# A change to a kernel

A Trainium2 kernel in raw Bass. Each change is traced through the code before it is run; then its result is given, and at the end why.

## The inputs

From the reference program:

~~~python
D_MODEL = 1024
BATCH = 1
SEQ = 256
DEPTH = 1
PLE_DIM = 256
MOBA_HEADS = 8
MOBA_HEAD_DIM = 64
MOBA_BLOCK = 256
MOBA_TOPK = 3
MOBA_Q_CHUNK = 32
ROPE_THETA = 500000.0
PARTIAL_ROT = MOBA_HEAD_DIM // 4
MOBA_W = MOBA_HEADS * MOBA_HEAD_DIM
MLA_HEADS = 8
MLA_Q_LORA = 512
MLA_KV_LORA = 256
MLA_NOPE = 64
MLA_ROPE = 32
MLA_V = 64
MLA_QK = MLA_NOPE + MLA_ROPE
MLA_ROPE_THETA = 10000.0
ATTN_Q_BLOCK = 128
PEER_HEADS = 8
PEER_N_KEYS = 128
PEER_N_EXPERTS = PEER_N_KEYS * PEER_N_KEYS
PEER_KEY_DIM = 256
PEER_TOPK = 16
PEER_TOKEN_CHUNK = 128
N_BRANCH = 2
IN_SPLITS = [MOBA_W, 2 * MOBA_W, 3 * MOBA_W, 3 * MOBA_W + MLA_Q_LORA,
             3 * MOBA_W + MLA_Q_LORA + MLA_KV_LORA,
             3 * MOBA_W + MLA_Q_LORA + MLA_KV_LORA + MLA_ROPE,
             3 * MOBA_W + MLA_Q_LORA + MLA_KV_LORA + MLA_ROPE + D_MODEL]
IN_COLS = 3 * MOBA_W + MLA_Q_LORA + MLA_KV_LORA + MLA_ROPE + N_BRANCH * D_MODEL
DEEPNORM_ALPHA = (2.0 * DEPTH) ** 0.25
NEG_INF = -1e30
def setup_inputs(seed: int = 0) -> dict:
    key = jax.random.key(seed)
    ks = jax.random.split(key, 24)
    f32 = jnp.float32
    L, D = DEPTH, D_MODEL
    def nrm(k, shape, scale):
        return jax.random.normal(k, shape, f32) * scale
    return {
        "x": nrm(ks[0], (BATCH, SEQ, D), 1.0),
        "p": nrm(ks[1], (DEPTH, BATCH, SEQ, PLE_DIM), 1.0),
        "w_in": nrm(ks[2], (L, D, IN_COLS), D ** -0.5),
        "b_gates": nrm(ks[3], (L, N_BRANCH, D), 0.02),
        "mla_q_norm": 1.0 + nrm(ks[4], (L, MLA_Q_LORA), 0.02),
        "w_q_up": nrm(ks[5], (L, MLA_Q_LORA, MLA_HEADS * MLA_QK), MLA_Q_LORA ** -0.5),
        "mla_kv_norm": 1.0 + nrm(ks[6], (L, MLA_KV_LORA), 0.02),
        "w_kv_up": nrm(ks[7], (L, MLA_KV_LORA, MLA_HEADS * (MLA_NOPE + MLA_V)), MLA_KV_LORA ** -0.5),
        "w_branch_moba": nrm(ks[8], (L, MOBA_W, D), MOBA_W ** -0.5),
        "w_branch_mla": nrm(ks[9], (L, MLA_HEADS * MLA_V, D), (MLA_HEADS * MLA_V) ** -0.5),
        "w_out": nrm(ks[10], (L, D, D), D ** -0.5 * DEEPNORM_BETA),
        "ln1_g": 1.0 + nrm(ks[11], (L, D), 0.02),
        "ln1_b": nrm(ks[12], (L, D), 0.02),
        "peer_w_q": nrm(ks[13], (L, D, PEER_HEADS * PEER_KEY_DIM), D ** -0.5),
        "peer_sub_keys": nrm(ks[14], (L, PEER_HEADS, 2, PEER_N_KEYS, PEER_KEY_DIM // 2), (PEER_KEY_DIM // 2) ** -0.5),
        "peer_u": nrm(ks[15], (L, PEER_N_EXPERTS, D), D ** -0.5),
        "peer_v": nrm(ks[16], (L, PEER_N_EXPERTS, D), DEEPNORM_BETA),
        "w_ple_proj": nrm(ks[17], (L, PLE_DIM, D), PLE_DIM ** -0.5 * DEEPNORM_BETA),
        "w_ple_gate": nrm(ks[18], (L, D, D), D ** -0.5),
        "b_ple_gate": nrm(ks[19], (L, D), 0.02),
        "ln2_g": 1.0 + nrm(ks[20], (L, D), 0.02),
        "ln2_b": nrm(ks[21], (L, D), 0.02),
    }
def setup_inputs(seed=0):
    import zlib
    import numpy as np
    out = dict(_drawn_inputs(seed))
    spreads = {}
    factors = {'b_gates': 8.0,
     'mla_q_norm': 7.383,
     'mla_kv_norm': 5.68,
     'b_ple_gate': 30.446,
     'ln2_g': 8.792,
     'ln2_b': 8.126}
    for name, (base, spread) in spreads.items():
        noise = np.random.default_rng([zlib.crc32(name.encode()), seed]).standard_normal(out[name].shape)
        drawn = base * np.exp(spread * noise) if base else spread * noise
        out[name] = __import__('jax').numpy.asarray(drawn.astype(out[name].dtype))
    for name, factor in factors.items():
        out[name] = (out[name] * factor).astype(out[name].dtype)
    return out
~~~

## The kernel

This version passes the check below. Parts that the changes do not touch are left out, as marked.

~~~python
from contextlib import ExitStack
import numpy as np
import concourse.bass as bass
from concourse import mybir
P = 128
D = 1024
T = 256
NT = T // P
KD = D // P
H = 8
DH = 64
ROT = DH // 4
QLORA, KVLORA, ROPE = 512, 256, 32
DQK = DH + ROPE
W = H * DH
Q0, K0, V0, CQ0, CKV0, KR0 = 0, W, 2 * W, 3 * W, 3 * W + QLORA, 3 * W + QLORA + KVLORA
TOK = KR0 + ROPE
IN_COLS = TOK + 2 * D
CHUNK = 256
PH = 8
NK = 128
DKH = 128
HP = 2 * PH
TK = 16
SLOTS = PH * TK
PLE = 256
OHT = 8
HEADS_AHEAD = 3
SIMS_AFTER = {3: 0, 8: 1, 12: 2}
FIRST = 4
SCORES_AHEAD = HEADS_AHEAD + 1
SLOTS_P = HEADS_AHEAD + 1
AHEAD = 20
ALPHA = 2.0 ** 0.25
LN_EPS, RMS_EPS = 1e-5, 1e-6
NEG = -1e30
LOWEST = -3.0e38
F32 = mybir.dt.float32
F32R = mybir.dt.float32r
U32 = mybir.dt.uint32
BF16 = mybir.dt.bfloat16
ALU = mybir.AluOpType
ACT = mybir.ActivationFunctionType
AX_X = mybir.AxisListType.X
C_ID, C_MASK, C_IOTA, C_ROPE = 0, P, P + T, 2 * P + T
ROPE_W = 2 * ROT + 2 * ROPE
C_COLS = C_ROPE + NT * ROPE_W
B_GATE, B_QN, B_KVN = 0, 2 * KD, 2 * KD + QLORA // P
B_COLS = B_KVN + KVLORA // P
KB = 1024
class Banks:
    def __init__(self, ctx, nc, psum, order):
        self.psum = psum
        self.full = [ctx.enter_context(nc.semaphore(f"bank_full{b}")) for b in range(8)]
        self.drained = [ctx.enter_context(nc.semaphore(f"bank_drained{b}")) for b in range(8)]
        self.order = order
        self.at = {name: g for g, name in enumerate(order)}
    def fill(self, pe, name):
        g = self.at[name]
        if g >= 8:
            pe.wait_ge(self.drained[g % 8], g // 8)
        return self.psum[g % 8]
    def filled(self, name, last):
        last.then_inc(self.full[self.at[name] % 8], 1)
    def read(self, eng, name):
        g = self.at[name]
        eng.wait_ge(self.full[g % 8], g // 8 + 1)
        return self.psum[g % 8]
    def drain(self, name, last):
        last.then_inc(self.drained[self.at[name] % 8], 1)
    def await_drained(self, eng, name):
        g = self.at[name]
        eng.wait_ge(self.drained[g % 8], g // 8 + 1)
class Steps:
    def __init__(self, ctx, nc, name):
        self.sem = ctx.enter_context(nc.semaphore(name))
        self.n = 0
    def done(self, ins):
        ins.then_inc(self.sem, 1)
        self.n += 1
    def wait(self, eng):
        eng.wait_ge(self.sem, self.n)
def over(eng, lo, hi, step, unroll=4):
    rounds = (hi - lo) // unroll
    if rounds:
        with eng.Fori(0, rounds) as i:
            for r in range(unroll):
                step(i * unroll + (lo + r), lo + r)
    for b in range(lo + rounds * unroll, hi):
        step(b, b)
def group_order():
    o = [("tok", c, n) for c in range(TOK_CHUNKS) for n in range(NT)]
    o += [("gate", j) for j in range(0, 4)]
    o += [("qT", n) for n in range(NT)] + [("kT", n) for n in range(NT)]
    o += [("gate", j) for j in range(4, 8)]
    o += [("cqT", n) for n in range(NT)] + [("ckvT", n) for n in range(NT)] + [("krT",)]
    o += [("gate", j) for j in range(8, 12)]
    o += [("qup", n, c) for n in range(NT) for c in range(2)]
    o += [("knT", g) for g in range(H // 2)]
    o += [("vm", n) for n in range(NT)]
    o += [("gate", j) for j in range(12, 16)]
    o += [("qmT", n, c) for n in range(NT) for c in range(2)]
    o += [("S", h) for h in range(SCORES_AHEAD)]
    for h in range(2 * H):
        o += [("PT", h)]
        if h + SCORES_AHEAD < 2 * H:
            o += [("S", h + SCORES_AHEAD)]
        o += [("Y", h)]
    o += [("br", c) for c in range(KD)]
    o += [("mix", n, c) for n in range(NT) for c in range(2)]
    o += [("hT", n, c) for n in range(NT) for c in range(2)]
    for hp in range(HP):
        o += [("pq", hp)]
        if hp in SIMS_AFTER:
            o += [("sim", n, SIMS_AFTER[hp]) for n in range(NT)]
    o += [("sim", n, 3) for n in range(NT)]
    o += [("slotT", w) for w in range(3)]
    return o
def memory(nc):
    m = {}
    base = -(-nc.sbuf_base // 32) * 32
    def put(name, shape, off, dt=F32):
        size = int(np.prod(shape[1:])) * (2 if dt == BF16 else 4)
        m[name] = nc.alloc_sbuf_tensor_at(name, shape, dt, offset=base + off)
        return off + -(-size // 32) * 32
# ... lines 126 to 131 left out
    o = put("sigT", [P, 2, KD, T], o)
    qk = o
    o = put("qT", [P, W // P, T], o)
    o = put("kT", [P, W // P, T], o)
# ... lines 136 to 141 left out
    o = put("w_kv_up", [P, KVLORA // P, H * 2 * DH], o)
    o = put("w_br", [P, 2, W // P, D], o)
    o = put("scratch", [P, QLORA + KVLORA + 2 * T], o)
    assert o <= 196 * KB, o
    w_up = (QLORA // P * H * DQK + KVLORA // P * H * 2 * DH) * 4
    attn = o - 4 * (QLORA + KVLORA + 2 * T) - 2 * W // P * D * 4 - w_up
    attn = put("probs", [P, SLOTS_P, NT, T], attn)
    put("probsT", [P, HEADS_AHEAD, 3, P], attn)
    put("xT", [P, KD, T], 180 * KB)
    m["qm"] = m["tok"]
    put("yT_hi", [P, 2, W // P, T], 0, F32R)
    put("yT_lo0", [P, W // P, T], 64 * KB, F32R)
    put("yT_lo1", [P, W // P, T], qk + 8 * KB, F32R)
    at = put("wb_hi", [P, 2, 2 * W // P, P], qk + 14 * KB, F32R)
    put("wb_lo", [P, 2, 2 * W // P, P], at, F32R)
    put("mergedT", [P, KD, T], qk)
    put("w_out", [P, KD, D], 16 * KB)
    put("x_tok", [P, NT, D], 48 * KB)
    put("ln1", [P, 2, D], 56 * KB)
    put("h", [P, NT, D], 196 * KB)
    o = put("consts", [P, C_COLS], 204 * KB)
    o = put("cols", [P, B_COLS], o)
    o = put("small", [P, 160], o)
    assert base + o <= nc.sbuf_usable_end, o
    put("G", [P, NK, T], 0)
    o = put("b_raw", [P, 2, KD, P], 8 * KB)
    o = put("subk", [P, HP, NK], o)
    o = put("pqT", [P, HP, T], o)
    o = put("sims", [P, NT, HP, NK], o)
    o = put("sims2", [P, 4, NK], o)
    assert o <= 64 * KB, o
    o = put("b_hi", [P, 4, KD, P], 64 * KB, F32R)
    o = put("b_lo", [P, 4, KD, P], o, F32R)
    assert o <= 128 * KB, o
    put("ahead", [P, AHEAD, T], 128 * KB)
    o = put("cand", [P, 2, TK * TK], 152 * KB)
    o = put("cand2", [P, 2, TK * TK], o)
    o = put("eq", [P, 2, SLOTS // 4, TK], o)
    o = put("topv", [P, NT, HP, TK], o)
    o = put("topi", [P, NT, HP, TK], o, U32)
    o = put("topf", [P, NT, HP, TK], o)
    o = put("best", [P, NT, PH, TK], o)
    o = put("bpos", [P, NT, PH, TK], o, U32)
    o = put("bab", [P, 2, SLOTS // 4], o, U32)
    o = put("babf", [P, 2, SLOTS // 4], o)
    o = put("slot", [P, 3, NT, SLOTS], o)
    o = put("ex", [P, NT, PH, TK], o)
    o = put("pstat", [P, 2, NT, PH], o)
    assert o <= 176 * KB, o
    assert AHEAD <= 20
    o = put("gateT", [P, T], 148 * KB)
    o = put("keys", [P, 2, T], o, BF16)
    o = put("iota_t", [P, NK, OHT], o, BF16)
    assert o == 152 * KB, o
    o = put("oh1_plain", [P, 2, NK, OHT], o, BF16)
    o = put("oh1", [P, 2, OHT, NK], o)
    o = put("oh2", [P, 2, OHT, NK], o)
    assert o <= 176 * KB, o
    put("oh2_plain", [P, 2, NK, OHT], 192 * KB, BF16)
    o = put("u_raw", [P, 2, KD, P], 128 * KB)
    o = put("u_hi", [P, 2, KD, P], o, F32R)
    o = put("u_lo", [P, 2, KD, P], o, F32R)
# ... lines 204 to 237 left out
def half_stats(nc, steps, st, z, c):
    steps.done(nc.vector.bn_stats(st[:, 6 * c:6 * c + 6], z[:, c * 512:(c + 1) * 512]))
# ... lines 240 to 254 left out
PAIRS = [(n, c) for n in range(NT) for c in range(2)]
HALVES = (slice(0, KD // 2), slice(KD // 2, KD))
QUP = ((0, 5 * DQK), (5 * DQK, H * DQK))
W_STARTS = list(range(0, KR0, CHUNK)) + list(range(TOK, IN_COLS, CHUNK))
W_WIDTHS = [CHUNK] * (KR0 // CHUNK - 1) + [CHUNK + ROPE] + [CHUNK] * (2 * D // CHUNK)
TOK_CHUNKS = KR0 // CHUNK
GPC = CHUNK // P
CQ_CHUNK = CQ0 // CHUNK
def front(nc, io, m, bank, block_in):
# ... lines 264 to 271 left out
    with ExitStack() as ctx:
        def sem(name):
            return ctx.enter_context(nc.semaphore(name))
        c_in, b_in = sem("consts_in"), sem("cols_in")
# ... lines 276 to 286 left out
        b_first_ok = sem("block_first_split")
        b_first_hi_ok, h_hi_ok = sem("block_first_hi"), sem("h_hi_ready")
# ... lines 289 to 296 left out
        merged_ok = Steps(ctx, nc, "merged_ready")
# ... lines 298 to 300 left out
        def _(sp):
            xT = io["xT"].rearrange("(k p) t -> p k t", p=P)
            w_in = io["w_in"].rearrange("(k p) c -> p k c", p=P)
            for i, half in enumerate(HALVES):
                sp.dma_start(m["xT"][:, half], xT[:, half]).then_inc(x_in[i], 16)
                sp.dma_start(m["w_raw"][:, 0, half, 0:CHUNK], w_in[:, half, 0:CHUNK]).then_inc(w_first_in[i], 16)
            for c in range(n_chunks):
                if c == 2:
                    sp.wait_ge(w_first_ok, 2)
                if c > 2:
                    sp.wait_ge(w_ok, c - 2)
                a, w = W_STARTS[c], W_WIDTHS[c]
                if c:
                    sp.dma_start(m["w_raw"][:, c % 2, :, 0:w], w_in[:, :, a:a + w]).then_inc(w_in_sem[c % 2], 16)
                if c == 1:
                    sp.dma_start(m["consts"][:], io["consts"]).then_inc(c_in, 16)
                    sp.dma_start(m["cols"][:], io["cols"]).then_inc(b_in, 16)
                if 4 <= c < 4 + QLORA // P:
                    k = c - 4
                    sp.dma_start(m["w_q_up"][:, k, :], io["w_q_up"][k * P:(k + 1) * P, :]).then_inc(wq_in, 16)
                if 11 <= c < 11 + KVLORA // P:
                    k = c - 11
                    sp.dma_start(m["w_kv_up"][:, k, :], io["w_kv_up"][k * P:(k + 1) * P, :]).then_inc(wkv_in, 16)
            for b, w in enumerate(("w_branch_moba", "w_branch_mla")):
                sp.dma_start(m["w_br"][:, b], io[w].rearrange("(k p) c -> p k c", p=P)).then_inc(wb_in, 16)
            for j in (13, 15):
                bank.read(sp, ("gate", j))
            sp.dma_start(m["w_out"][:], io["w_out"].rearrange("(k p) c -> p k c", p=P)).then_inc(wo_in, 16)
            sp.dma_start(m["x_tok"][:], io["x"].rearrange("(n p) d -> p n d", p=P)).then_inc(xt_in, 16)
            sp.dma_start(m["ln1"][:, 0, :], io["ln1_g"].partition_broadcast(P)).then_inc(ln_in, 16)
            sp.dma_start(m["ln1"][:, 1, :], io["ln1_b"].partition_broadcast(P)).then_inc(ln_in, 16)
            for b in range(FIRST + 2):
                if b >= 2:
                    sp.wait_ge(b_first_ok, b - 1)
                sp.dma_start(m["b_raw"][:, b % 2], io["peer_wqT"][b]).then_inc(block_in[b % 2], 16)
        @block.tensor
        def _(pe):
            def split_matmul(out, w, x, k, last):
                nc.tensor.matmul(out, w[0], x[0], start=(k == 0), stop=False)
                nc.tensor.matmul(out, w[0], x[1], start=False, stop=False)
                return nc.tensor.matmul(out, w[1], x[0], start=False, stop=last)
            def gate(j):
                c = TOK_CHUNKS + j // GPC
                if j % GPC == 0:
                    pe.wait_ge(w_ok, c)
                ps = bank.fill(pe, ("gate", j))
                cols = slice(j % GPC * P, (j % GPC + 1) * P)
                for k in range(KD):
                    last = split_matmul(ps[:, 0:T], [m[w][:, c % 2, k, cols] for w in ("wi_hi", "wi_lo")],
                                        [m[x][:, k, :] for x in ("x_hi", "x_lo")], k, k == KD - 1)
                bank.filled(("gate", j), last)
            def turn(name, blocks, width=P):
                ps = bank.fill(pe, name)
                for i, b in enumerate(blocks):
                    last = nc.tensor.transpose(ps[0:width, i * P:(i + 1) * P], b, ident)
                bank.filled(name, last)
# ... lines 357 to 398 left out
            KK = KVLORA // P
# ... lines 400 to 421 left out
            def operands(h):
                if h < H:
                    r = slice(DH * (h % 2), DH * (h % 2) + DH)
                    return m["qT"][r, h // 2, :], m["kT"][r, h // 2, :]
                return m["qmT"][0:DQK, h - H, :], m["kmT"][0:DQK, h - H, :]
# ... lines 427 to 442 left out
                bank.filled(("S", h), nc.tensor.matmul(ps[:, P:P + T], q[:, P:T], k[:, :], start=True, stop=True))
# ... lines 444 to 464 left out
            for c in range(KD):
                pe.wait_ge(wb_ok, c + 1)
                ps = bank.fill(pe, ("br", c))
                for b in range(2):
                    K = W // P
# ... lines 470 to 479 left out
                        last = nc.tensor.matmul(ps[:, :], m["mergedT"][:, k, n * P:(n + 1) * P],
                                                m["w_out"][:, k, c * 512:(c + 1) * 512],
                                                start=(k == 0), stop=(k == KD - 1))
# ... lines 483 to 488 left out
        def _(act):
            def copy_out(name, dst, src):
                bank.drain(name, nc.scalar.activation(dst, src(bank.read(act, name)), ACT.Copy))
            def w_hi(c):
                act.wait_ge(w_in_sem[c % 2], 16 * ((c + 1) // 2))
                if c >= 2:
                    used = c - 2
                    bank.read(act, ("tok", used, NT - 1) if used < TOK_CHUNKS
                              else ("gate", GPC * (used - TOK_CHUNKS) + GPC - 1))
                w = W_WIDTHS[c]
                nc.scalar.activation(m["wi_hi"][:, c % 2, :, 0:w], m["w_raw"][:, c % 2, :, 0:w],
                                     ACT.Copy).then_inc(w_hi_ok, 1)
            for i, half in enumerate(HALVES):
                act.wait_ge(x_in[i], 16)
                nc.scalar.activation(m["x_hi"][:, half], m["xT"][:, half], ACT.Copy).then_inc(x_hi_ok, 1)
                act.wait_ge(w_first_in[i], 16)
                nc.scalar.activation(m["wi_hi"][:, 0, half, 0:CHUNK], m["w_raw"][:, 0, half, 0:CHUNK], ACT.Copy).then_inc(w_first_hi_ok, 1)
            w_hi(1)
            for c in range(TOK_CHUNKS):
# ... lines 508 to 522 left out
            nc.scalar.activation(rs, ss, ACT.Sqrt).then_inc(root_ready, 1)
            act.wait_ge(b_in, 16)
            def gate(j):
                ps = bank.read(act, ("gate", j))
                bank.drain(("gate", j), nc.scalar.activation(m["sigT"][:, j // KD, j % KD, :], ps[:, 0:T], ACT.Sigmoid,
                                                             bias=m["cols"][:, B_GATE + j:B_GATE + j + 1]))
                c = TOK_CHUNKS + j // GPC + 2
                if j % GPC == GPC - 1 and c < n_chunks:
                    w_hi(c)
# ... lines 532 to 553 left out
            def expo(h):
                act.wait_ge(nmax.sem, h + 1)
                for n in range(NT):
                    w = (n + 1) * P
                    pr = m["probs"][:, h % SLOTS_P, n, 0:w]
                    last = nc.scalar.activation(pr, pr, ACT.Exp, bias=nmx[:, 2 * h + n:2 * h + n + 1],
                                                accum_out=den[:, 2 * h + n:2 * h + n + 1])
                last.then_inc(exped, 1)
            def y_hi(h):
                ps = bank.read(act, ("Y", h))
                r = slice(DH * (h % 2), DH * (h % 2) + DH)
                nc.scalar.activation(m["yT_hi"][r, h // H, h % H // 2, :], ps[0:DH, 0:T], ACT.Copy).then_inc(y_hi_ok, 1)
            def wb_hi(c):
                if c == 0:
                    act.wait_ge(wb_in, 32)
                    bank.read(act, ("S", 2 * H - 1))
                if c >= 2:
                    bank.read(act, ("br", c - 2))
                nc.scalar.activation(m["wb_hi"][:, c % 2].rearrange("p (b k) e -> p b k e", b=2),
                                     m["w_br"][:, :, :, c * P:(c + 1) * P], ACT.Copy).then_inc(wb_hi_ok, 1)
            expo(0)
            expo(1)
            for h in range(2 * H):
                if h + 2 < 2 * H:
                    expo(h + 2)
                else:
                    wb_hi(h + 2 - 2 * H)
                if h >= 2:
                    y_hi(h - 2)
                if h >= HEADS_AHEAD:
                    bank.read(act, ("Y", h - HEADS_AHEAD))
                copy_out(("PT", h), m["probsT"][:, h % HEADS_AHEAD].rearrange("p a b -> p (a b)"), lambda ps: ps[:, 0:3 * P])
            y_hi(2 * H - 2)
            y_hi(2 * H - 1)
            for c in range(2, KD):
                wb_hi(c)
            nc.scalar.activation(st[:, 17:18], ident[:, 0:1], ACT.Sqrt)
            bank.read(act, ("br", KD - 1))
            for b in range(FIRST):
                act.wait_ge(block_in[b % 2], 16 * (b // 2 + 1))
                nc.scalar.activation(m["b_hi"][:, b], m["b_raw"][:, b % 2], ACT.Copy).then_inc(b_first_hi_ok, 1)
            for n in range(NT):
                act.wait_ge(var_ok, n + 1)
                nc.scalar.activation(st[:, 15:16], st[:, 14:15], ACT.Sqrt).then_inc(std_ok, 1)
            for j, (n, c) in enumerate(PAIRS):
                ps = bank.read(act, ("hT", n, c))
                nc.scalar.activation(m["h_hi"][:, 4 * c:4 * c + 4, n * P:(n + 1) * P],
                                     ps[:, :].rearrange("p (k t) -> p k t", t=P), ACT.Copy).then_inc(h_hi_ok, 1)
        @block.vector
        def _(dve):
            tmp = [m["scratch"][:, QLORA + KVLORA + i * T:QLORA + KVLORA + (i + 1) * T] for i in range(2)]
            def table(n, rot):
                o = C_ROPE + n * ROPE_W + (0 if rot == ROT else 2 * ROT)
                return m["consts"][:, o:o + 2 * rot]
            def temps(heads, rot):
                return [x[:, 0:heads * rot].rearrange("p (h d) -> p h d", d=rot) for x in tmp]
            def w_lo(c):
                dve.wait_ge(w_hi_ok, c)
                w = W_WIDTHS[c]
                nc.vector.tensor_tensor(m["wi_lo"][:, c % 2, :, 0:w], m["w_raw"][:, c % 2, :, 0:w],
                                        m["wi_hi"][:, c % 2, :, 0:w].bitcast(F32), ALU.subtract).then_inc(w_ok, 1)
# ... lines 615 to 654 left out
            for _ in range(2):
                w_lo(next(chunks))
            dve.wait_ge(b_in, 16)
            for which, K, col in (("cqT", QLORA // P, B_QN), ("ckvT", KVLORA // P, B_KVN)):
                for n in range(NT):
# ... lines 660 to 685 left out
            def normalise(h):
                dve.wait_ge(exped, h + 1)
                dv.done(nc.vector.reciprocal(rden[:, 2 * h:2 * h + 2], den[:, 2 * h:2 * h + 2]))
                dv.wait(dve)
                for n in range(NT):
                    pr = m["probs"][:, h % SLOTS_P, n, 0:(n + 1) * P]
                    last = nc.vector.tensor_scalar(pr, pr, rden[:, 2 * h + n:2 * h + n + 1], None, ALU.mult)
                probs_ok.done(last)
            def keep_y(h):
                ps = bank.read(dve, ("Y", h))
                r = slice(DH * (h % 2), DH * (h % 2) + DH)
                dve.wait_ge(y_hi_ok, h + 1)
                bank.drain(("Y", h), nc.vector.tensor_tensor(
                    m[f"yT_lo{h // H}"][r, h % H // 2, :], ps[0:DH, 0:T],
                    m["yT_hi"][r, h // H, h % H // 2, :].bitcast(F32), ALU.subtract))
            def wb_lo(c):
                dve.wait_ge(wb_hi_ok, c + 1)
                nc.vector.tensor_tensor(m["wb_lo"][:, c % 2].rearrange("p (b k) e -> p b k e", b=2),
                                        m["w_br"][:, :, :, c * P:(c + 1) * P],
                                        m["wb_hi"][:, c % 2].bitcast(F32).rearrange("p (b k) e -> p b k e", b=2),
                                        ALU.subtract).then_inc(wb_ok, 1)
# ... lines 707 to 717 left out
            wb_lo(1)
            for j in range(2 * KD):
                bank.await_drained(dve, ("gate", j))
            for c in range(KD):
                ps = bank.read(dve, ("br", c))
                t = m["probs"][:, c % 2]
                bank.drain(("br", c), nc.vector.tensor_tensor(t, ps[:, :].rearrange("p (b t) -> p b t", b=2),
                                                              m["sigT"][:, :, c, :], ALU.mult))
                if c + 2 < KD:
                    wb_lo(c + 2)
                bank.await_drained(dve, ("br", c))
                merged_ok.done(nc.vector.tensor_tensor(m["mergedT"][:, c, :], t[:, 0, :], t[:, 1, :], ALU.add))
            merged_ok.wait(dve)
            for b in range(FIRST):
                dve.wait_ge(b_first_hi_ok, b + 1)
                nc.vector.tensor_tensor(m["b_lo"][:, b], m["b_raw"][:, b % 2], m["b_hi"][:, b].bitcast(F32),
                                        ALU.subtract).then_inc(b_first_ok, 1)
            dve.wait_ge(xt_in, 16)
            dve.wait_ge(ln_in, 32)
            for n in range(NT):
                z = m["x_tok"][:, n, :]
                for c in range(2):
                    ps = bank.read(dve, ("mix", n, c))
                    zc = z[:, c * 512:(c + 1) * 512]
                    bank.drain(("mix", n, c), nc.vector.scalar_tensor_tensor(
                        out=zc, in0=zc, scalar=ALPHA, in1=ps[:, :], op0=ALU.mult, op1=ALU.add))
                    bank.await_drained(dve, ("mix", n, c))
                    half_stats(nc, dv, st, z, c)
                layer_norm(nc, dve, dv, st, z, m["h"][:, n, :], m["ln1"][:, 0, :], m["ln1"][:, 1, :],
                           var_ok, std_ok, n, h_ok)
            for j, (n, c) in enumerate(PAIRS):
                dve.wait_ge(h_hi_ok, j + 1)
                ps = bank.read(dve, ("hT", n, c))
                t = slice(n * P, (n + 1) * P)
                bank.drain(("hT", n, c), nc.vector.tensor_tensor(
                    m["h_lo"][:, 4 * c:4 * c + 4, t], ps[:, :].rearrange("p (k t) -> p k t", t=P),
                    m["h_hi"][:, 4 * c:4 * c + 4, t].bitcast(F32), ALU.subtract))
def split_product(nc, out, w_hi, w_lo, x_hi, x_lo):
    for k in range(KD):
        nc.tensor.matmul(out, w_hi[:, k, :], x_hi[:, k, :], start=(k == 0), stop=False)
        nc.tensor.matmul(out, w_hi[:, k, :], x_lo[:, k, :], start=False, stop=False)
        last = nc.tensor.matmul(out, w_lo[:, k, :], x_hi[:, k, :], start=False, stop=(k == KD - 1))
    return last
def route(nc, io, m, bank, b_in, v_in):
    consts = m["consts"]
    ident, iota = consts[:, C_ID:C_ID + P], consts[:, C_IOTA:C_IOTA + NK]
    iota16 = consts[:, C_IOTA:C_IOTA + TK]
    GT = 4
    RINGS = 2
    RAW, RING = 2, 4
    BODY = RINGS * OHT
    BANKS = BODY // GT
    with ExitStack() as ctx:
        def sem(name):
            return ctx.enter_context(nc.semaphore(name))
        subk_in = sem("sub_keys_in")
        exp_ok = sem("gate_exp_ready")
        b_hi_ok = sem("block_hi_ready")
        b_ok = sem("block_split")
        b_done = sem("block_done")
        a_gelu = sem("ahead_gelu")
        oh1_ok = sem("onehot1_ready")
        oh_ready = sem("onehot_ready")
        g_full = sem("g_bank_full")
        g_free = sem("g_bank_free")
# ... lines 783 to 786 left out
        keys_ok = Steps(ctx, nc, "key_numbers_ready")
        block = ctx.enter_context(nc.Block())
        @block.sync
        def _(sp):
            def load(src, base):
                def step(b, s):
                    sp.wait_ge(b_ok, b + base + 1)
                    sp.dma_start(m["b_raw"][:, s % RAW], src[bass.ds(b, 1)].rearrange("o p k e -> (o p) k e")
                                 ).then_inc(b_in[s % RAW], 16)
                return step
            sp.dma_start(m["subk"][:], io["subkT"].rearrange("h d n -> d h n")).then_inc(subk_in, 16)
            over(sp, FIRST + RAW, HP, load(io["peer_wqT"], 0))
            over(sp, 0, AHEAD, load(io["uT"], HP))
            sp.wait_ge(oh1_ok, T // OHT + RINGS)
            sp.dma_start(m["v_raw"][:, 0], io["v"][0]).then_inc(v_in[0], 16)
        @block.gpsimd
        def _(pool):
            def split_lo(b, s):
                pool.wait_ge(b_hi_ok, b + 1)
                pool.wait_ge(b_done, b + 1)
                nc.gpsimd.tensor_tensor(m["b_lo"][:, s % RING], m["b_raw"][:, s % RAW],
                                        m["b_hi"][:, s % RING].bitcast(F32), ALU.subtract).then_inc(b_ok, 1)
            over(pool, FIRST, HP + AHEAD, split_lo)
        @block.tensor
        def _(pe):
            def product(b, s, out):
                if not (isinstance(b, int) and b < FIRST):
                    pe.wait_ge(b_ok, b + 1 + RAW)
                return split_product(nc, out, m["b_hi"][:, s % RING], m["b_lo"][:, s % RING], m["h_hi"], m["h_lo"])
            def similarities(c):
                if c == 0:
                    pe.wait_ge(subk_in, 16)
                for i in range(4):
                    bank.await_drained(pe, ("pq", 4 * c + i))
                for n in range(NT):
                    ps = bank.fill(pe, ("sim", n, c))
                    for i in range(4):
                        hp = 4 * c + i
                        last = nc.tensor.matmul(ps[:, i * NK:(i + 1) * NK], m["pqT"][:, hp, n * P:(n + 1) * P],
                                                m["subk"][:, hp, :], start=True, stop=True)
                    bank.filled(("sim", n, c), last)
            for hp in range(HP):
                bank.filled(("pq", hp), product(hp, hp, bank.fill(pe, ("pq", hp))[:, 0:T]))
                if hp in SIMS_AFTER:
                    similarities(SIMS_AFTER[hp])
            similarities(3)
            spare = [len(bank.order) + n for n in range(2)]
            for n in range(2):
                name = bank.order[spare[n] - 8]
                bank.await_drained(pe, name)
            def activations(b, s):
                pe.wait_ge(a_gelu, b + 1)
                product(b + HP, s, bank.psum[spare[s % 2] % 8][:, 0:T]).then_inc(b_done, 1)
            over(pe, 0, AHEAD, activations)
            pe.wait_ge(a_gelu, AHEAD + 2)
            for w in range(3):
                if w < 2:
                    pe.wait_ge(keys_ok.sem, 2)
                else:
                    pe.wait_ge(slot_ok.sem, 1)
                ps = bank.fill(pe, ("slotT", w))
                for n in range(NT):
                    last = nc.tensor.transpose(ps[:, n * P:(n + 1) * P], m["slot"][:, w, n, :], ident)
                bank.filled(("slotT", w), last)
            for w in range(3):
                bank.await_drained(pe, ("slotT", w))
            with pe.Fori(0, T // BODY) as i:
                for g in range(BANKS):
                    pe.wait_ge(g_free, i * BANKS + g + 1)
                    slot, t0 = g * GT // OHT, g * GT % OHT
                    if t0 == 0:
                        pe.wait_ge(oh1_ok, i * RINGS + RINGS + slot + 1)
                        pe.wait_ge(oh_ready, i * RINGS + RINGS + slot + 1)
                    for j in range(GT):
                        last = nc.tensor.matmul(bank.psum[g][:, j * NK:(j + 1) * NK], m["oh2"][:, slot, t0 + j, :],
                                                m["oh1"][:, slot, t0 + j, :], start=True, stop=True)
                    last.then_inc(g_full, 1)
        @block.scalar
        def _(act):
            act.sem_inc(b_hi_ok, FIRST)
            act.sem_inc(b_ok, RAW + FIRST)
            act.sem_inc(b_done, RING)
            act.sem_inc(a_gelu, 2)
            def split_hi(b, s):
                act.wait_ge(b_in[s % RAW], 16 * (b // 2 + 1) if isinstance(b, int) else b * 8 + (16 - 8 * (s % 2)))
                act.wait_ge(b_done, b + 1)
                nc.scalar.activation(m["b_hi"][:, s % RING], m["b_raw"][:, s % RAW], ACT.Copy).then_inc(b_hi_ok, 1)
            def keep_sims(c):
                for n in range(NT):
                    ps = bank.read(act, ("sim", n, c))
                    bank.drain(("sim", n, c), nc.scalar.activation(
                        m["sims"][:, n, 4 * c:4 * c + 4, :], ps[:, :].rearrange("p (i k) -> p i k", k=NK), ACT.Copy))
            LEAD = FIRST - 1
            for hp in range(HP):
                if hp:
                    split_hi(hp + LEAD, hp + LEAD)
                ps = bank.read(act, ("pq", hp))
                act.sem_inc(b_done, 1)
                bank.drain(("pq", hp), nc.scalar.activation(m["pqT"][:, hp, :], ps[:, 0:T], ACT.Copy))
                if hp in SIMS_AFTER:
                    keep_sims(SIMS_AFTER[hp])
            keep_sims(3)
            def gelu(b, s):
                act.wait_ge(b_done, b + HP + 1 + RING)
                nc.scalar.activation(m["ahead"][:, bass.ds(b, 1), :].rearrange("p o t -> p (o t)"),
                                     bank.psum[(len(bank.order) + s % 2) % 8][:, 0:T],
                                     ACT.Gelu).then_inc(a_gelu, 1)
            over(act, 0, AHEAD - LEAD, lambda b, s: (split_hi(b + HP + LEAD, s + LEAD), gelu(b, s)))
            for b in range(AHEAD - LEAD, AHEAD):
                gelu(b, b)
            nc.scalar.activation(m["small"][:, 156:157], ident[:, 0:1], ACT.Exp)
            act.wait_ge(exp_in.sem, 1)
            nc.scalar.activation(m["ex"][:], m["ex"][:], ACT.Exp).then_inc(exp_ok, 1)
            for w in range(3):
                bank.await_drained(act, ("slotT", w))
            act.sem_inc(g_free, BANKS)
            act.sem_inc(g_full, BANKS)
            act.sem_inc(oh1_ok, RINGS)
            act.sem_inc(oh_ready, RINGS)
            def widen(j, s):
                act.wait_ge(plain1_ok, j + 1)
                act.wait_ge(g_full, j * (OHT // GT) + OHT // GT)
                nc.scalar.activation(m["oh1"][:, s % RINGS], m["oh1_plain"][:, s % RINGS].rearrange("p k t -> p t k"),
                                     ACT.Copy).then_inc(oh1_ok, 1)
            def store(j, s):
                for g in range(OHT // GT):
                    act.wait_ge(g_full, j * (OHT // GT) + BANKS + g + 1)
                    nc.scalar.activation(m["G"][:, :, bass.ds(j * OHT + GT * g, GT)],
                                         bank.psum[(s % RINGS) * (OHT // GT) + g][:, :].rearrange("p (t i) -> p i t", t=GT),
                                         ACT.Copy).then_inc(g_free, 1)
            last = T // OHT - 1
            widen(0, 0)
            over(act, 0, last, lambda j, s: (widen(j + 1, s + 1), store(j, s)), unroll=RINGS)
            store(last, last)
# ... lines 921 to 1009 left out
def experts(nc, io, m, bank, v_in):
# ... lines 1011 to 1013 left out
    BANKS = 4
    RING = 2
    RAW_OVER = RING * KD * P // T
    HI_OVER = 2 * RAW_OVER
    with ExitStack() as ctx:
        def sem(name):
            return ctx.enter_context(nc.semaphore(name))
# ... lines 1021 to 1029 left out
        SLICES = 75
        SPLITS = SLICES + BANKS
        block = ctx.enter_context(nc.Block())
        def loads(b, s):
            return 16 * (b // 2 + 1) if isinstance(b, int) else b * 8 + (16 - 8 * (s % 2))
        @block.sync
        def _(sp):
            def load_v(b, s):
                sp.wait_ge(v_ok, b + 1)
                sp.dma_start(m["v_raw"][:, s % RING], io["v"][bass.ds(b, 1)].rearrange("o p d -> (o p) d")
                             ).then_inc(v_in[s % RING], 16)
            def load_u(b, s):
                sp.wait_ge(u_ok, b - AHEAD + 1)
                sp.dma_start(m["u_raw"][:, s % RING], io["uT"][bass.ds(b, 1)].rearrange("o p k e -> (o p) k e")
                             ).then_inc(u_in[s % RING], 16)
            def load(b, s):
                load_v(b, s)
                load_u(b + 1, s + 1)
            over(sp, 1, AHEAD - 1, load_v)
            sp.wait_ge(prod_ok, RAW_OVER)
            over(sp, AHEAD - 1, SLICES, load)
            w_g = io["w_ple_gate"].rearrange("(k p) c -> p k c", p=P)
            sp.sem_inc(gate_in, 16)
            with sp.Fori(0, KD) as i:
                for r in range(BANKS):
                    load(i * BANKS + (SLICES + r), SLICES + r)
                sp.wait_ge(gate_in, i * 16 + 16)
                sp.dma_start(m["w_g_raw"][:, bass.ds(i, 1), :], w_g[:, bass.ds(i, 1), :]).then_inc(gate_in, 16)
            after = SLICES + KD * BANKS
            over(sp, after, after + BANKS, load)
            sp.dma_start(m["w_ple_proj"][:], io["w_ple_proj"].rearrange("(k p) c -> p k c", p=P)).then_inc(tail_in, 16)
            sp.dma_start(m["pT"][:], io["pT"].rearrange("(k p) t -> p k t", p=P)).then_inc(tail_in, 16)
            over(sp, after + BANKS, NK - 1, load)
            for j, w in enumerate(("b_ple_gate", "ln2_g", "ln2_b")):
                sp.dma_start(m["rows"][:, j, :], io[w].partition_broadcast(P)).then_inc(tail_in, 16)
            load_v(NK - 1, NK - 1)
            sp.wait_ge(tail_in, 16 * 5)
        @block.tensor
        def _(pe):
            def activations(b, s):
                pe.wait_ge(u_ok, b - AHEAD + 1 + RING)
                pe.wait_ge(w_ok, b + 1)
                split_product(nc, acts[s % BANKS], m["u_hi"][:, s % RING], m["u_lo"][:, s % RING],
                              m["h_hi"], m["h_lo"]).then_inc(uh_done, 1)
            def values(b, s):
                pe.wait_ge(v_ok, b + 1 + RING)
                pe.wait_ge(w_ok, b + 1 + BANKS)
                first = isinstance(b, int) and b == 0
                v = s % RING
                for n in range(NT):
                    t = slice(n * P, (n + 1) * P)
                    for w, x, start in (("w_hi", "v_hi", first), ("w_hi", "v_lo", False), ("w_lo", "v_hi", False)):
                        for c in range(2):
                            last = nc.tensor.matmul(out[n][c][:, :], m[w][:, v, t], m[x][:, v, c * 512:(c + 1) * 512],
                                                    start=start, stop=False, skip_group_check=True)
                last.then_inc(wv_done, 1)
            for b in range(3):
                values(b, b)
            over(pe, 3, AHEAD - 1, values)
            over(pe, AHEAD - 1, NK - 1, lambda b, s: (activations(b + 1, s + 1), values(b, s)))
            values(NK - 1, NK - 1)
        @block.scalar
        def _(act):
            for free, depth in ((u_ok, RING), (v_ok, RING), (uh_done, RING), (wv_done, RING), (w_ok, BANKS)):
                act.sem_inc(free, depth)
            def u_hi(b, s):
                act.wait_ge(u_in[s % RING], loads(b - AHEAD, s))
                act.wait_ge(uh_done, b - AHEAD + 1)
                nc.scalar.activation(m["u_hi"][:, s % RING], m["u_raw"][:, s % RING], ACT.Copy).then_inc(u_hi_ok, 1)
            def gelu(b, s):
                act.wait_ge(uh_done, b - AHEAD + 1 + RING)
                nc.scalar.activation(acts[s % BANKS], acts[s % BANKS], ACT.Gelu).then_inc(gelu_ok, 1)
            def v_and_w_hi(b, s):
                act.wait_ge(v_in[s % RING], loads(b, s))
                act.wait_ge(wv_done, b + 1)
                nc.scalar.activation(m["v_hi"][:, s % RING], m["v_raw"][:, s % RING], ACT.Copy).then_inc(v_hi_ok, 1)
                act.wait_ge(prod_ok, b + 1)
                nc.scalar.activation(m["w_hi"][:, s % RING], prods[s % BANKS], ACT.Copy).then_inc(w_hi_ok, 1)
            over(act, 0, AHEAD - 1, v_and_w_hi)
            act.wait_ge(prod_ok, HI_OVER)
            u_hi(AHEAD, AHEAD)
            v_and_w_hi(AHEAD - 1, AHEAD - 1)
            def step(b, s):
                u_hi(b + 1, s + 1)
                gelu(b, s)
                v_and_w_hi(b, s)
            over(act, AHEAD, SPLITS, step)
            with act.Fori(0, KD) as i:
                for r in range(BANKS):
                    step(i * BANKS + (SPLITS + r), SPLITS + r)
                act.wait_ge(gate_in, i * 16 + 32)
                nc.scalar.activation(m["w_g_hi"][:, bass.ds(i, 1), :], m["w_g_raw"][:, bass.ds(i, 1), :],
                                     ACT.Copy).then_inc(gate_hi_ok, 1)
            over(act, SPLITS + KD * BANKS, NK - 1, step)
            gelu(NK - 1, NK - 1)
            v_and_w_hi(NK - 1, NK - 1)
        @block.vector
        def _(dve):
            def u_lo(b, s):
                dve.wait_ge(u_hi_ok, b - AHEAD + 1)
                dve.wait_ge(uh_done, b - AHEAD + 1)
                nc.vector.tensor_tensor(m["u_lo"][:, s % RING], m["u_raw"][:, s % RING],
                                        m["u_hi"][:, s % RING].bitcast(F32), ALU.subtract).then_inc(u_ok, 1)
            def gated(b, s, a):
                nc.vector.tensor_tensor(prods[s % BANKS], a, m["G"][:, bass.ds(b, 1), :].rearrange("p o t -> p (o t)"),
                                        ALU.mult).then_inc(prod_ok, 1)
            def v_and_w_lo(b, s):
                v = s % RING
                dve.wait_ge(v_hi_ok, b + 1)
                nc.vector.tensor_tensor(m["v_lo"][:, v], m["v_raw"][:, v], m["v_hi"][:, v].bitcast(F32),
                                        ALU.subtract).then_inc(v_ok, 1)
                dve.wait_ge(w_hi_ok, b + 1)
                nc.vector.tensor_tensor(m["w_lo"][:, v], prods[s % BANKS], m["w_hi"][:, v].bitcast(F32),
                                        ALU.subtract).then_inc(w_ok, 1)
            def step_ahead(b, s):
                gated(b, s, m["ahead"][:, bass.ds(b, 1), :].rearrange("p o t -> p (o t)"))
                v_and_w_lo(b, s)
            def step(b, s):
                dve.wait_ge(gelu_ok, b - AHEAD + 1)
                gated(b, s, acts[s % BANKS])
                v_and_w_lo(b, s)
            def with_u(b, s):
                u_lo(b + 1, s + 1)
                step(b, s)
            over(dve, 0, AHEAD - 1, step_ahead)
            gated(AHEAD - 1, AHEAD - 1, m["ahead"][:, AHEAD - 1, :])
            dve.wait_ge(prod_ok, AHEAD)
            u_lo(AHEAD, AHEAD)
            v_and_w_lo(AHEAD - 1, AHEAD - 1)
            over(dve, AHEAD, SPLITS, with_u)
            with dve.Fori(0, KD) as i:
                for r in range(BANKS):
                    with_u(i * BANKS + (SPLITS + r), SPLITS + r)
                dve.wait_ge(gate_hi_ok, i + 1)
                k = bass.ds(i, 1)
                nc.vector.tensor_tensor(m["w_g_lo"][:, k, :], m["w_g_raw"][:, k, :],
                                        m["w_g_hi"][:, k, :].bitcast(F32), ALU.subtract)
            over(dve, SPLITS + KD * BANKS, NK - 1, with_u)
            step(NK - 1, NK - 1)
def tail(nc, io, m, bank):
# ... lines 1170 to 1172 left out
    with ExitStack() as ctx:
        def sem(name):
            return ctx.enter_context(nc.semaphore(name))
# ... lines 1176 to 1188 left out
        def _(pe):
            for j, (n, c) in enumerate(pairs):
                pe.wait_ge(r_ok.sem, j + 1)
                for i in range(4):
                    last = nc.tensor.transpose(psum[j][:, i * P:(i + 1) * P],
                                               m["r"][:, n, (4 * c + i) * P:(4 * c + i + 1) * P], ident)
                last.then_inc(rT_full, 1)
            for j, (n, c) in enumerate(pairs):
                for k in range(PLE // P):
                    last = nc.tensor.matmul(psum[4 + j][:, :], m["pT"][:, k, n * P:(n + 1) * P],
                                            m["w_ple_proj"][:, k, halves[c]], start=(k == 0), stop=(k == PLE // P - 1))
                last.then_inc(proj_full, 1)
            for j, (n, c) in enumerate(pairs):
                pe.wait_ge(rT_lo_ok, 2 * (n + 1))
                t = slice(n * P, (n + 1) * P)
                for k in range(KD):
                    nc.tensor.matmul(psum[j][:, :], m["rT_hi"][:, k, t], m["w_g_hi"][:, k, halves[c]],
                                     start=(k == 0), stop=False)
                    nc.tensor.matmul(psum[j][:, :], m["rT_hi"][:, k, t], m["w_g_lo"][:, k, halves[c]],
                                     start=False, stop=False)
                    last = nc.tensor.matmul(psum[j][:, :], m["rT_lo"][:, k, t], m["w_g_hi"][:, k, halves[c]],
                                            start=False, stop=(k == KD - 1))
                last.then_inc(gate_full, 1)
        @block.scalar
        def _(act):
            for j, (n, c) in enumerate(pairs):
                act.wait_ge(rT_full, j + 1)
                nc.scalar.activation(m["rT_hi"][:, 4 * c:4 * c + 4, n * P:(n + 1) * P],
                                     psum[j][:, :].rearrange("p (k t) -> p k t", t=P), ACT.Copy).then_inc(rT_hi_ok, 1)
            for n in range(NT):
                for c in range(2):
                    act.wait_ge(logit_ok.sem, 2 * n + c + 1)
                    x = m["sig"][:, n, halves[c]]
                    nc.scalar.activation(x, x, ACT.Sigmoid).then_inc(sig_ok, 1)
                if n == NT - 1:
                    nc.scalar.activation(st[:, 18:19], ident[:, 0:1], ACT.Sqrt)
                act.wait_ge(var_ok, n + 1)
                nc.scalar.activation(st[:, 15:16], st[:, 14:15], ACT.Sqrt).then_inc(std_ok, 1)
        @block.vector
        def _(dve):
            for j, (n, c) in enumerate(pairs):
                r_ok.done(nc.vector.scalar_tensor_tensor(out=m["r"][:, n, halves[c]], in0=m["h"][:, n, halves[c]],
                                                         scalar=ALPHA, in1=psum[4 + j][:, :],
                                                         op0=ALU.mult, op1=ALU.add))
            for j, (n, c) in enumerate(pairs):
                dve.wait_ge(rT_hi_ok, j + 1)
                hi = m["rT_hi"][:, 4 * c:4 * c + 4, n * P:(n + 1) * P]
                nc.vector.tensor_tensor(m["rT_lo"][:, 4 * c:4 * c + 4, n * P:(n + 1) * P],
                                        psum[j][:, :].rearrange("p (k t) -> p k t", t=P), hi.bitcast(F32),
                                        ALU.subtract).then_inc(rT_lo_ok, 1)
            r_ok.wait(dve)
            for n in range(NT):
                for c in range(2):
                    j = 2 * n + c
                    z = m["z"][:, n, halves[c]]
                    dve.wait_ge(gate_full, j + 1)
                    logit_ok.done(nc.vector.tensor_tensor(m["sig"][:, n, halves[c]], psum[j][:, :],
                                                          m["rows"][:, 0, halves[c]], ALU.add))
                    dve.wait_ge(proj_full, j + 1)
                    dve.wait_ge(sig_ok, j + 1)
                    dv.done(nc.vector.tensor_tensor(z, m["sig"][:, n, halves[c]], psum[4 + j][:, :], ALU.mult))
                    dv.wait(dve)
                    dv.done(nc.vector.tensor_tensor(z, z, m["r"][:, n, halves[c]], ALU.add))
                    dv.wait(dve)
                    half_stats(nc, dv, st, m["z"][:, n, :], c)
                layer_norm(nc, dve, dv, st, m["z"][:, n, :], m["y_out"][:, n, :], m["rows"][:, 1, :],
                           m["rows"][:, 2, :], var_ok, std_ok, n, y_ok)
        @block.sync
        def _(sp):
            for j, (n, c) in enumerate(pairs):
                sp.wait_ge(y_ok.sem, j + 1)
                sp.dma_start(io["out"][n * P:(n + 1) * P, halves[c]], m["y_out"][:, n, halves[c]]).then_inc(out_done, 16)
            sp.wait_ge(out_done, 16 * len(pairs))
def program(nc, io):
    m = memory(nc)
    with ExitStack() as ctx:
        psum = [ctx.enter_context(nc.psum_tensor(f"bank{b}", [P, 512], F32)) for b in range(8)]
        bank = Banks(ctx, nc, psum, group_order())
        b_in = [ctx.enter_context(nc.semaphore(f"block_slot{k}")) for k in range(2)]
        v_in = [ctx.enter_context(nc.semaphore(f"v_slot{k}")) for k in range(2)]
        front(nc, io, m, bank, b_in)
        route(nc, io, m, bank, b_in, v_in)
        experts(nc, io, m, bank, v_in)
        tail(nc, io, m, bank)
def constants():
    c = np.zeros((P, C_COLS), np.float32)
    c[:, C_ID:C_ID + P] = np.eye(P, dtype=np.float32)
    q, k = np.arange(P)[:, None], np.arange(P)[None, :]
    c[:, C_MASK + P:C_MASK + T] = np.where(k <= q, 0.0, NEG)
    c[:, C_IOTA:C_IOTA + NK] = np.arange(NK)
    for n in range(NT):
        o = C_ROPE + n * ROPE_W
        for rot, theta in ((ROT, 500000.0), (ROPE, 10000.0)):
            inv = np.power(np.float32(theta), -np.arange(0, rot, 2, dtype=np.float32) / np.float32(rot))
# ... lines 1283 to 1287 left out
def kernel(**inputs):
# ... lines 1289 to 1317 left out
    feeds, io = {}, {}
    for name, a in arrays.items():
        a = np.ascontiguousarray(a)
        feeds[f"{name}_dram"] = a
        io[name] = nc.dram_tensor(f"{name}_dram", a.shape, mybir.dt.from_np(a.dtype), kind="ExternalInput").ap()
    io["out"] = nc.dram_tensor("out_dram", (T, D), F32, kind="ExternalOutput").ap()
# ... lines 1324 to 1327 left out
~~~

## The check

Each version is built for the chip and then run in the instruction-level simulator with its race detector on. The run must end, and the outputs must be finite and agree with the reference within bounds. A version can fail by a data race, a semaphore race, a deadlock, NaN or inf, wrong values, a read of memory that it has not written, or a refusal by the build. The simulator fills memory that was never written with NaN and refuses most reads of bytes that still belong to an earlier tile.

## Change 1, to the kernel above

~~~diff
--- before.py
+++ after.py
@@ -27,6 +27,7 @@
 OHT = 8
 HEADS_AHEAD = 3
 SIMS_AFTER = {3: 0, 8: 1, 12: 2}
+BLOCKS = 4
 FIRST = 4
 SCORES_AHEAD = HEADS_AHEAD + 1
 SLOTS_P = HEADS_AHEAD + 1
@@ -164,14 +165,15 @@
     o = put("small", [P, 160], o)
     assert base + o <= nc.sbuf_usable_end, o
     put("G", [P, NK, T], 0)
-    o = put("b_raw", [P, 2, KD, P], 8 * KB)
-    o = put("subk", [P, HP, NK], o)
+    o = put("subk", [P, HP, NK], 8 * KB)
     o = put("pqT", [P, HP, T], o)
     o = put("sims", [P, NT, HP, NK], o)
     o = put("sims2", [P, 4, NK], o)
     assert o <= 64 * KB, o
     o = put("b_hi", [P, 4, KD, P], 64 * KB, F32R)
     o = put("b_lo", [P, 4, KD, P], o, F32R)
+    assert o <= qk + 8 * KB, o
+    o = put("b_raw", [P, BLOCKS, KD, P], 112 * KB)
     assert o <= 128 * KB, o
     put("ahead", [P, AHEAD, T], 128 * KB)
     o = put("cand", [P, 2, TK * TK], 152 * KB)
@@ -329,10 +331,11 @@
             sp.dma_start(m["x_tok"][:], io["x"].rearrange("(n p) d -> p n d", p=P)).then_inc(xt_in, 16)
             sp.dma_start(m["ln1"][:, 0, :], io["ln1_g"].partition_broadcast(P)).then_inc(ln_in, 16)
             sp.dma_start(m["ln1"][:, 1, :], io["ln1_b"].partition_broadcast(P)).then_inc(ln_in, 16)
-            for b in range(FIRST + 2):
-                if b >= 2:
-                    sp.wait_ge(b_first_ok, b - 1)
-                sp.dma_start(m["b_raw"][:, b % 2], io["peer_wqT"][b]).then_inc(block_in[b % 2], 16)
+            bank.read(sp, ("br", KD - 1))
+            for b in range(FIRST + BLOCKS):
+                if b >= BLOCKS:
+                    sp.wait_ge(b_first_ok, b - BLOCKS + 1)
+                sp.dma_start(m["b_raw"][:, b % BLOCKS], io["peer_wqT"][b]).then_inc(block_in[b % BLOCKS], 16)
         @block.tensor
         def _(pe):
             def split_matmul(out, w, x, k, last):
@@ -590,8 +593,8 @@
             nc.scalar.activation(st[:, 17:18], ident[:, 0:1], ACT.Sqrt)
             bank.read(act, ("br", KD - 1))
             for b in range(FIRST):
-                act.wait_ge(block_in[b % 2], 16 * (b // 2 + 1))
-                nc.scalar.activation(m["b_hi"][:, b], m["b_raw"][:, b % 2], ACT.Copy).then_inc(b_first_hi_ok, 1)
+                act.wait_ge(block_in[b], 16)
+                nc.scalar.activation(m["b_hi"][:, b], m["b_raw"][:, b], ACT.Copy).then_inc(b_first_hi_ok, 1)
             for n in range(NT):
                 act.wait_ge(var_ok, n + 1)
                 nc.scalar.activation(st[:, 15:16], st[:, 14:15], ACT.Sqrt).then_inc(std_ok, 1)
@@ -730,7 +733,7 @@
             merged_ok.wait(dve)
             for b in range(FIRST):
                 dve.wait_ge(b_first_hi_ok, b + 1)
-                nc.vector.tensor_tensor(m["b_lo"][:, b], m["b_raw"][:, b % 2], m["b_hi"][:, b].bitcast(F32),
+                nc.vector.tensor_tensor(m["b_lo"][:, b], m["b_raw"][:, b], m["b_hi"][:, b].bitcast(F32),
                                         ALU.subtract).then_inc(b_first_ok, 1)
             dve.wait_ge(xt_in, 16)
             dve.wait_ge(ln_in, 32)
@@ -764,7 +767,7 @@
     iota16 = consts[:, C_IOTA:C_IOTA + TK]
     GT = 4
     RINGS = 2
-    RAW, RING = 2, 4
+    RAW, RING = BLOCKS, 4
     BODY = RINGS * OHT
     BANKS = BODY // GT
     with ExitStack() as ctx:
@@ -868,7 +871,7 @@
             act.sem_inc(b_done, RING)
             act.sem_inc(a_gelu, 2)
             def split_hi(b, s):
-                act.wait_ge(b_in[s % RAW], 16 * (b // 2 + 1) if isinstance(b, int) else b * 8 + (16 - 8 * (s % 2)))
+                act.wait_ge(b_in[s % RAW], b * 4 + (16 - 4 * (s % RAW)))
                 act.wait_ge(b_done, b + 1)
                 nc.scalar.activation(m["b_hi"][:, s % RING], m["b_raw"][:, s % RAW], ACT.Copy).then_inc(b_hi_ok, 1)
             def keep_sims(c):
@@ -1264,7 +1267,7 @@
     with ExitStack() as ctx:
         psum = [ctx.enter_context(nc.psum_tensor(f"bank{b}", [P, 512], F32)) for b in range(8)]
         bank = Banks(ctx, nc, psum, group_order())
-        b_in = [ctx.enter_context(nc.semaphore(f"block_slot{k}")) for k in range(2)]
+        b_in = [ctx.enter_context(nc.semaphore(f"block_slot{k}")) for k in range(BLOCKS)]
         v_in = [ctx.enter_context(nc.semaphore(f"v_slot{k}")) for k in range(2)]
         front(nc, io, m, bank, b_in)
         route(nc, io, m, bank, b_in, v_in)
~~~

### Trace

1. The hunks, in order.
 - `BLOCKS = 4` is a new constant.
 - `memory`: `subk` moves to 8 KB, with `pqT`, `sims`, `sims2` following it. `b_raw` grows to four slots and moves to 112 KB. One assert on `qk + 8 * KB` is added.
 - Front sync: a wait on ("br", 7) is added, then eight block loads over four slots and four semaphores.
 - Front scalar and vector: `b_raw[:, b]`, each block waiting for 16.
 - `route`: `RAW = BLOCKS`, and a new count in `split_hi`.
 - `program`: four `block_slot` semaphores.

2. Sizes. A `b_raw` slot is 8·128·4 = 4 KB, so the four span 112 to 128 KB and `assert o <= 128 * KB` holds with equality. `b_hi` and `b_lo` take 16 KB each from 64 KB and end at 96 KB. `subk` 8–16, `pqT` 16–32, `sims` 32–48 and `sims2` 48–50 KB are below 64. `subk` is loaded in the route block, after the front block, so its new bytes meet no live `w_out` or `x_tok`.

3. Front loads. For b = 0..3 only the new br wait applies. For b = 4..7, `sp.wait_ge(b_first_ok, b - BLOCKS + 1)` asks for 1..4. The front vector loop adds one increment per block after reading `b_raw[:, b]`. The vector's wait on `b_first_hi_ok` puts the scalar read before that increment, so both readers of slot b are done before block 4 + b lands. Scalar waits `block_in[b]` ≥ 16, one DMA's full count; the second DMA of that slot starts only after the split of block b, so it cannot fill that count.

4. Route counts. `split_hi` at b = 4, s = 4 waits 16 + 16 − 0 = 32 on slot 0: blocks 0 and 4. At b = 7 it waits 28 + 16 − 12 = 32. At b = 19, s = 3 the wait is 76 + 16 − 12 = 80, the fifth load of slot 3. At b = 35, s%4 = 3, it is 144, the ninth. Each agrees with b // 4 + 1 loads.

5. Could the sync engine overwrite a slot still being read in route? `b_ok` is seeded with RAW + FIRST = 8. The first load is b = 8 and waits for 9, the increment of the split of block 4, which used slot 0. The first `uT` load is block 16 and waits for 17, the split of block 12 in slot 0. The last, block 35, waits for 36, the split of block 31 in slot 3. The scalar's read precedes through `b_hi_ok`. Tensor waits b + 1 + RAW: block 4 needs 9, its own split. No count here is off, and no cycle appears.

6. Now the new bytes in the front. Which buffers did 112–128 KB hold? `yT_lo1` is at qk + 8 KB, `wb_hi` at qk + 14 KB, `wb_lo` ends at qk + 30 KB, and `mergedT` is at qk with 8·256·4 = 8 KB. Everything hangs on qk, which comes after six left-out lines and `sigT`.

7. The printed lines bound qk. After qk come `qT` and `kT` (8 KB), then left-out buffers, then `w_kv_up` (8), `w_br` (32) and `scratch` (5). `wb_lo` ends at qk + 30. `attn`, computed back from the end, starts where the up-projection weights start. The names used but not placed in print, `cqT` 4, `ckvT` 2, `qmT` 8, `kmT` 8, `vm` 4 and `w_q_up` 12 KB, fill the six missing lines 136–141 and give a total of qk + 91 KB. `assert o <= 196 * KB` then gives qk ≤ 105 KB.

8. Below qk, the unplaced names are `w_raw`, `wi_hi`, `wi_lo`, `x_hi`, `x_lo` and `tok`, again six for lines 126–131. The accesses require 2·8·288·4 = 18,432 bytes for each of the first three, since the width reaches CHUNK + ROPE = 288. They require 8,192 bytes for each x half. `tok` with TOK = 2336 columns for two token tiles takes 18,688. The sum is 55,296 + 16,384 + 18,688 = 90,368. `sigT` adds 16,384, giving 106,752 bytes, or 104.25 KB. The left-out lines themselves are not seen, so this is a reconstruction; it agrees with the bound of step 7 (195.25 of 196) and with `yT_lo0` at 64–68 KB lying below `tok`.

9. Does the new assert keep `mergedT` away from `b_raw`? `assert o <= qk + 8 * KB` stands before `b_raw` is placed, when o is 96 KB. It compares the end of `b_lo` with the end of `mergedT`; 96 ≤ 112.25 holds and says nothing of the 112 KB start. With qk = 104.25 KB, `mergedT` occupies 106,752 to 114,944 and `b_raw` begins at 114,688. The overlap is 256 bytes: `mergedT[:, 7, 192:256]` shares bytes with the start of `b_raw[:, 0]`.

10. Does a wait separate the two? Sync's new line `bank.read(sp, ("br", KD - 1))` waits for the tensor's last branch product. That covers the reads of `yT_lo1`, `wb_hi` and `wb_lo`: MATMULs complete in program order, as the Trainium skill's TensorE page states, so a full bank 7 group means earlier br reads are finished. It does not cover `mergedT`. After the same `full` count, the vector engine drains br 7 and only then writes `m["mergedT"][:, 7, :]`; the mix matmuls read it later still. No sync wait names `merged_ok` or a mix bank. The block 0 DMA and that write are therefore unordered, as are the DMA and the mix reads.

11. Scalar's read of `b_raw[:, 0]` adds another unordered access: `b_hi` starts on `block_in[0]` and ("br", 7), neither of which follows the vector write of the shared bytes. The former place of `b_raw`, 8–16 KB, touched no such buffer, so the fault would be new.

12. Other places. In route, `G` at 0–128 KB contains `b_raw` as it did before, and is stored only after the gelu of the last ahead block, whose product waited on the last split. Two more semaphores are added; a total against the limit cannot be formed from the printed lines.

13. Weighing. Slot counts, waits and seeds are consistent. The one fault is placement: the first block's DMA against the last row of `mergedT`, unordered on every schedule, with a race report expected before any wrong value. The forecast is a data race. The remaining doubt is the reconstructed qk: at 104 KB or less, no overlap would remain.

Verdict before the run: it fails with a data race (chance of passing: 21 in 100).

### Result

The version failed with a data race.

~~~text
RaceCondition: Single-core race (core 0)
WRITE(mergedT_75) without proper synchronization with prior op WRITE(b_raw_90) that updates block_slot0 to 16, but this WRITE only waited on block_slot0 >= 0. The prior op is SDMA packets on HWDGE queue of SP (qSPDynamicHW) engines 0,1,2,3,4,5,6,7,8,9,10,11,12,13,14,15 (#34 on engine 0).
Prior Instruction I-189 :  SP DMACopy wait:S[bank_full0]>=15 out=[dt.float32@b_raw_90_set:[[4096, 128], [1, 1024]]] in=[dt.float32@peer_wqT_dram_set:[[1024, 128], [1, 1024]]] queue=qSPDynamicHW mode=Copy oob_is_err=True cce_op=AluOpType.bypass single_packet=False ant_dge_precooked=True  update:S[block_slot0]+=16
Current Instruction I-2432 : DVE TensorTensor wait:S[bank_drained0]>=15 out=[dt.float32@mergedT_75_set+1792:[[2048, 128], [1, 256]]] in=[dt.float32@probs_67_set+512:[[2048, 128], [1, 256]], dt.float32@probs_67_set+768:[[2048, 128], [1, 256]]] op=AluOpType.add  update:S[merged_ready]++1
~~~

## Trying a fix

Steps 9 and 10 found it: `mergedT_75_set+1792` is `mergedT[:, 7, :]`, written by DVE I-2432, whose printed wait names only `bank_drained0`, while SP's I-189 fills `b_raw` slot 0 after `bank_full0>=15`. Disjoint bytes would repair it; vacated 8–16 KB supplies them and keeps the loads early.

~~~diff
--- before.py
+++ after.py
@@ -156,5 +156,5 @@
     at = put("wb_hi", [P, 2, 2 * W // P, P], qk + 14 * KB, F32R)
     put("wb_lo", [P, 2, 2 * W // P, P], at, F32R)
-    put("mergedT", [P, KD, T], qk)
+    put("mergedT", [P, KD, T], 8 * KB)
     put("w_out", [P, KD, D], 16 * KB)
     put("x_tok", [P, NT, D], 48 * KB)
~~~

`mergedT` takes exactly 8 KB and ends where `w_out` starts; `yT_hi` ends at 8 KB. The passing version kept `b_raw` there through the late front, so the space should be free, and `subk` arrives only in the next block. Other old users of 112 to 128 KB likely end before ("br", 7). The left-out placements and a second race behind the first remain as risks, but both look small. Chance of passing: 88 in 100.

The patched version passed the check.

The run confirms that `mergedT` fits at 8 to 16 KB and that no second race is reported once the bytes are separated; the patched version was not run on a chip. The patch cures the fault by separating the bytes. It adds no wait and keeps the four slots. The first four loads are "early" only in that they do not wait for the merge: the wait on ("br", 7) that change 1 put before them stays. The passing result bears out the forecast's "likely" about former users of 112 to 128 KB, which rested on left-out lines. `assert o <= qk + 8 * KB, o` still guards nothing that matters here.

## Why change 1 failed

The rule, from the code and the message: a wait on a matmul group orders what the tensor engine did, not what a consumer of that group writes later. The load and the vector engine's drain follow the same full bank, and neither waits for the other. Before the change no wait was needed between them, since `b_raw` lay at 8 to 16 KB, apart from `mergedT`.

A chip would be exposed too: the Trainium skill's architecture page calls unsynchronised access to one memory a real hazard. If the load lands first, block 0 is damaged; if it lands after the add but before the mix matmuls have finished reading, merged values are lost (not run).

The trace in hindsight. Step 10 decided it: the br 7 wait covers the tensor engine's reads but not the later vector write, which is one of the two accesses that the message names. Its words "a full bank 7 group" are a slip: ("br", 7) is group 112 of the order and lies in bank 0, as `bank_full0` in the message shows. The argument does not change.

Steps 7 and 8 rested on left-out placements. Their sums recount to 91 KB after `qk`, 106,752 bytes before it, and an end of 114,944 against 114,688. The first result settles the doubt in step 13, since the two buffers do overlap; the exact 256 bytes remain inferred.

Step 11's scalar read of slot 0 against the vector write was a true second exposure, not named by the message; the patched version does not have it, because the buffers no longer share bytes. The slot counts of steps 3 to 5 stand in the patched version, and it ran clean.

To carry over. When a buffer moves over bytes whose tenant is written by a consumer of a matmul group, check that the new load is ordered, by its own wait or through others, after that consumer's last write and the reads of it, not merely after the group is full. Compare both ends of the new range with each live buffer, since an assert on one end does not cover the other.
